# A change to a kernel

A Trainium2 kernel in raw Bass. Each change is traced through the code before it is run; then its result is given, and at the end why.

## The inputs

From the reference program:

~~~python
D_MODEL = 1024
BATCH = 1
SEQ = 256
DEPTH = 2
PLE_DIM = 256
HEAD_DIM = 64
DIFF_HEADS = 4
DSA_HEADS = 8
IDX_HEADS = 8
IDX_DIM = 64
TOPK_MAX = 256
N_GROUPS = 4
EXPERTS_PER_GROUP = 8
TOP_K_IN_GROUP = 2
D_EXPERT = 256
ROPE_THETA = 500000.0
ROT_DIM = HEAD_DIM // 4
Q_BLOCK = 128
LN_EPS = 1e-5
NEG_INF = -1e30
ALPHA = (2 * DEPTH) ** 0.25
BETA = (8 * DEPTH) ** -0.25
DIFF_WIDTH = DIFF_HEADS * 2 * HEAD_DIM
DSA_WIDTH = DSA_HEADS * HEAD_DIM
SPLIT_SIZES = (DIFF_WIDTH, DIFF_WIDTH, DIFF_WIDTH, DSA_WIDTH, DSA_WIDTH, DSA_WIDTH,
               IDX_HEADS * IDX_DIM, IDX_DIM, IDX_HEADS, D_MODEL, D_MODEL)
W_IN_COLS = sum(SPLIT_SIZES)
MLA_HEADS = 8
MLA_Q_RANK = 256
MLA_KV_RANK = 128
MLA_NOPE = 64
MLA_ROPE = 32
MLA_V = 64
MOBA_HEADS = 8
MOBA_HEAD_DIM = 64
MOBA_BLOCK = 256
MOBA_TOPK = 3
MOBA_Q_CHUNK = 32
RET_HEADS = 4
RET_QK_DIM = 64
RET_V_DIM = 128
RET_CHUNK = 128
RET_THETA = 10000.0
PARTIAL_ROPE_DIV = 4
ATTN_Q_BLOCK = 128
D_FF = 4 * D_MODEL
NORM_EPS = 1e-6
def setup_inputs(seed=0):
    out = dict(first_inputs(seed))
    for name, value in second_inputs(seed + 1).items():
        if name != "x":
            out[name + "_2"] = value
    return out
def setup_inputs(seed=0):
    import zlib
    import numpy as np
    out = dict(_drawn_inputs(seed))
    spreads = {}
    factors = {'diff_subln_g': 6.784,
     'b_route_group': 3.896,
     'b_route_expert': 4.376,
     'attn_norm_2': 2.962,
     'mla_q_norm_2': 8.0,
     'mla_kv_norm_2': 8.0,
     'ret_gn_w_2': 6.491,
     'ret_gn_b_2': 6.42,
     'final_norm_2': 7.451,
     'mlp_norm_2': 5.239}
    for name, (base, spread) in spreads.items():
        noise = np.random.default_rng([zlib.crc32(name.encode()), seed]).standard_normal(out[name].shape)
        drawn = base * np.exp(spread * noise) if base else spread * noise
        out[name] = __import__('jax').numpy.asarray(drawn.astype(out[name].dtype))
    for name, factor in factors.items():
        out[name] = (out[name] * factor).astype(out[name].dtype)
    return out
~~~

## The kernel

This version passes the check below. Parts that the changes do not touch are left out, as marked.

~~~python
import math
from contextlib import ExitStack
import numpy as np
import concourse.bass as bass
from concourse import mybir
F32 = mybir.dt.float32
F32R = mybir.dt.float32r
I32 = mybir.dt.int32
U32 = mybir.dt.uint32
ALU = mybir.AluOpType
ACT = mybir.ActivationFunctionType
AX = mybir.AxisListType
P = 128
S = 256
T = S // P
# ... lines 16 to 35 left out
W2 = dict(zip(("cq", "ckv", "kr", "mq", "mk", "mv", "rq", "rk", "rv", "rg", "g0", "g1", "g2"),
# ... lines 37 to 42 left out
SLOTS = 2 * S
WORDS = DEPTH * (D * (W1["gb"] + D) + 2 * 512 * D + D * D + D * (NG + NE) + 256 * D + D * D + NE * 3 * D * DE
                 + D * (W2["g2"] + D) + 256 * 768 + P * 1024 + 3 * 512 * D + D * D + 2 * D * DFF)
def offsets(table):
    at, out = 0, {}
    for name, n in table:
# ... lines 49 to 54 left out
         ("ret_gn_w_2", 4), ("ret_gn_b_2", 4))]
COL_AT, COL_N = offsets([((n, l), m) for n, l, m in COLS])
ROWS = [(n, l) for l in range(DEPTH) for n in ("ln1_g", "ln1_b", "ln2_g", "ln2_b", "small")] + [("final_norm_2", None)]
SMALL = ["b_route_group", "b_route_expert", "diff_lambda"]
# ... lines 59 to 64 stand in the diff
C1_AT, C1_N = offsets(C1_TABLE)
C2_AT, C2_N = offsets(C2_TABLE)
C3_N = SLOTS
CX_AT = {n: (C_N + a, m) for at in (C1_AT, C2_AT) for n, (a, m) in at.items()} | C_AT
def width(spec):
    return sum(kt * (c1 - c0) for _, _, _, kt, c0, c1 in spec)
def pos_of(i):
    return ((i % 2) + 2 * (i // 4)) * 2 + (i // 2) % 2
class Step:
    def __init__(self, kind, **fields):
        self.kind = kind
# ... lines 76 to 78 left out
class Plan:
# ... lines 80 to 87 left out
        self.spare, self.pace, self.lead, self.todo = [], 1, 0, []
# ... lines 89 to 91 left out
    def add(self, kind, **fields):
        s = Step(kind, **fields)
        self.steps.append(s)
        return s
    def bank(self, owner):
        self.owner.append(owner)
        return len(self.owner) - 1
# ... lines 99 to 101 left out
    def use(self, what, owner):
        self.owners.setdefault(what, []).append(owner)
        return len(self.owners[what]) - 1
    def now(self, what):
        return len(self.owners[what]) - 1
# ... lines 107 to 112 left out
    def fill(self, n=1):
        for _ in range(min(n, len(self.todo))):
            self.todo.pop(0)()
# ... lines 116 to 167 left out
    def wide(self, w, name, l, c, c0, n, src, owner="act", row=None, **fields):
# ... lines 169 to 194 left out
    def turn(self, name, l, n, width_, **fields):
        for g in range(0, n, 4):
            owner = self.either()
            self.add("turn", name=name, l=l, g=g // 4, first=g, n=min(4, n - g), w=width_, owner=owner, u=self.bank(owner), **fields)
# ... lines 199 to 202 left out
    def turn_split(self, name, l, n, at=0, between=None, **fields):
        pairs = range(2 * at, 2 * at + n, 2)
        if name in FLAT:
            for j in range(2):
                self.add("flat_split", name=name, l=l, j=j, **fields)
            return
        if name not in ("ln1", "ln2", "at0", "o2"):
            for j in pairs:
                self.add("turn_split", name=name, l=l, j=j // 2, n=min(2, 2 * at + n - j), u=self.bank("dve"), **fields)
            return
        for a in range(0, len(pairs), 2):
            for f in self.turn_steps(name, l, 4, at=pairs[a] // 2, **fields):
                f()
            if a == 0 and between is not None:
                between()
    def turn_steps(self, name, l, n, at=0, **fields):
        pairs = range(2 * at, 2 * at + n, 2)
        def turned(j):
            self.add("turn_split", name=name, l=l, j=j // 2, n=2, u=self.bank("dve" if j // 2 % 2 else "act"), **fields)
# ... lines 222 to 224 left out
    def gates(self, w, l, g, c0, src):
        use = self.use("GT", "dve")
        def block(j):
            i = self.take((w, (l,), 0, KD, c0 + 256 * j, c0 + 256 * (j + 1)))
            self.add("gate", l=l, g=g, c=j, i=i, u=self.bank("act"), src=src, use=use)
            self.release(i)
        return [lambda j=j: block(j) for j in range(4)]
    def branch(self, w, l, src, g, fa):
        gt, xt = self.now("GT"), self.now("XT")
        def block(h):
            i = self.take((w, (l,), 0, 4, 512 * h, 512 * (h + 1)))
            self.add("branch", l=l, src=src, g=g, c=h, i=i, u=[self.bank("dve"), self.bank("dve")], fa=fa, gt=gt, xt=xt)
            self.release(i)
        return [lambda h=h: block(h) for h in range(2)]
# ... lines 239 to 241 left out
    def attend(self, att, l, heads, fills, between=None, pre=0):
        scp, p = self.use("scp", "act"), self.use("P", "pe")
        self.add("scores", name=att, l=l, t=0, scp=scp)
        self.add("soft", name=att, l=l, t=0, p=p, scp=scp)
        if att != "diff":
            self.add("share", name=att, l=l, t=0)
        self.fill(pre)
        if between is not None:
            between()
        if att == "diff":
            self.add("mix", name=att, l=l, t=0)
        self.fill(fills[0])
        scp = self.use("scp", "act")
        self.add("scores", name=att, l=l, t=1, scp=scp)
        self.turn_p(att, l, 0, heads, p)
        p = self.use("P", "pe")
        self.add("soft", name=att, l=l, t=1, p=p, scp=scp)
        if att == "diff":
            self.add("mix", name=att, l=l, t=1)
        o = self.use("O", "pe" if att == "diff" else "dve")
        evict = "dve" if att == "diff" else "act"
        self.add("weighted", name=att, l=l, t=0, u=self.bank(evict), pt=self.now("PT"), o=o)
        if att != "diff":
            self.add("share", name=att, l=l, t=1)
        self.fill(fills[1])
        self.turn_p(att, l, 1, heads, p)
        self.fill(fills[2])
        self.add("weighted", name=att, l=l, t=1, u=self.bank(evict), pt=self.now("PT"), o=o)
    def turn_p(self, att, l, t, heads, p):
        nk = t + 1
        pt = self.use("PT", "pe")
        groups = 1 if att == "ret" or (att == "diff" and t == 0) else 2
        per = heads // groups * nk
        for g in range(groups):
            for first in range(0, per, 4):
                owner = "act" if att == "diff" else self.either()
                self.add("turn_p", name=att, l=l, t=t, g=g, first=g * per + first, n=min(4, per - first), owner=owner,
                         ends=g == groups - 1 and first + 4 >= per, u=self.bank(owner), p=p, pt=pt)
    def first_layer(self, l):
        src = ("x", l)
# ... lines 282 to 338 left out
        fa = self.use("FA", "pe")
# ... lines 340 to 345 left out
        fa = self.use("FA", "pe")
# ... lines 347 to 413 left out
        o, scp, xr = self.use("O", "dve"), self.use("scp", "dve"), self.use("FA", "pe")
# ... lines 415 to 466 left out
        last = len(self.specs) - 1
# ... lines 468 to 483 left out
    def second_layer(self, l):
        w, src = "w_in_2", ("attn", l)
# ... lines 486 to 512 left out
        fa = self.use("FA", "pe")
# ... lines 514 to 526 left out
        if l:
            self.columns(w, "mv", l, W2["mv"], 512, src)
            self.turn("QT", l, 16, 96)
        self.columns(w, "rv", l, W2["rv"], 512, src)
        if l == 0:
            self.turn("QT", l, 16, 96)
        self.add("rope", name="mq", l=l)
        self.add("scaled", l=l)
# ... lines 535 to 552 stand in the diff
        def mla_out():
            fa = self.use("FA", "pe")
            self.turn_split("o0", l, 4, o=self.now("O"), fa=fa)
# ... lines 556 to 577 stand in the diff
        self.fill(9)
        blocks = self.branch("w_branch_ret_2", l, "o2", "g2", fa)
        blocks[0]()
        self.add("merged", l=l, stage=2, last="o2", h=0, fa=None)
        blocks[1]()
        fa = self.use("FA", "pe")
# ... lines 584 to 589 left out
        self.turn_split("mlp", l, 4, xt=xt)
# ... lines 591 to 593 left out
        scp = self.use("scp", "dve")
# ... lines 595 to 621 left out
        self.turned, self.gathered = {}, {}
# ... lines 623 to 630 left out
class Signal:
    def __init__(self, sem, key, table, by=1):
        self.sem, self.key, self.table, self.by, self.n = sem, key, table, by, 0
        self.known = ("walked",) in table
    def inc(self, *names):
        self.n += self.by
        for name in names:
            self.table[self.key, name] = self.n
        return self.sem, self.by
# ... lines 640 to 646 left out
    def wait_ge(self, signal, *name):
        self.reach(signal, signal.at(name) if name else signal.n)
# ... lines 649 to 652 left out
def build(nc, plan, table, wts, rows, cols, consts, pos, x0, x0T, pT, out):
    ctx = ExitStack()
    with ctx:
        def sb(name, *shape, dt=F32):
            return ctx.enter_context(nc.sbuf_tensor(name, [P, *shape], dt))
        def signal(name, by=1):
            return Signal(ctx.enter_context(nc.semaphore(name)), name, table, by)
        pe_done, act_done, dve_done, pool_done = (signal(f"{n}_done") for n in ("pe", "act", "dve", "pool"))
# ... lines 661 to 664 left out
        cst_in, pos_in, cst1_in, rows_in, cols_in, x_in, cst2_in, cst3_in = (
# ... lines 666 to 675 left out
        FA = sb("FA", 4096, dt=F32R)
# ... lines 677 to 679 left out
        QKT = A[:, 5120:9216]
        V = sb("V", 4096)
        SC = sb("SC", 8, S)
        PT = sb("PT", 8, 2, P)
        O = sb("O", T, 512)
# ... lines 685 to 687 left out
        TMP2 = sb("TMP2", 1536)
# ... lines 689 to 712 left out
        PTF = PT[:, :, :, :].rearrange("p h k q -> p (h k q)")
# ... lines 714 to 726 left out
        scp = ctx.enter_context(nc.psum_tensor("scp", [P, 8, S], F32))
        bank = [ctx.enter_context(nc.psum_tensor(f"bank{i}", [P, 512], F32)) for i in range(4)]
# ... lines 729 to 733 left out
        def const(name):
            a, n = CX_AT[name]
            return CST[:, a:a + n]
# ... lines 737 to 758 left out
        def freed(what, use):
            return done[plan.owners[what][use]]
# ... lines 761 to 773 left out
        IT = QKT[:, 0:5 * S].rearrange("p (k s) -> p k s", k=5)
# ... lines 775 to 777 left out
        KT = QKT[0:96, 8 * S:16 * S].rearrange("p (k s) -> p k s", k=8)
        MT = QKT[:, 0:8 * S].rearrange("p (k s) -> p k s", k=8)
        RT = QKT[:, 8 * S:12 * S].rearrange("p (k s) -> p k s", k=4)
# ... lines 781 to 808 left out
        rq = [TMP2[:, j * 512:(j + 1) * 512].rearrange("p (m s) -> p m s", m=2) for j in range(2)]
# ... lines 810 to 816 left out
        STAGED = {"sq": SST, "dq": DST[:, :, 0:512], "dk": DST[:, :, 512:1024],
                  "dv": VT[:, :, 512:1024], "sv": VT[:, :, 0:512], "cq": CS, "mq": MST[:, :, 0:512], "mk": MST[:, :, 512:1024],
                  "mv": VT[:, :, 512:1024], "rv": VT[:, :, 1024:1536], "rq": RST}
        OF = O[:, :, :].rearrange("p t c -> p (t c)").rearrange("p (k s) -> p k s", k=4)
        TURNED = {"IT": (IST, IT), "ST": (SST, ST), "DT": (DST, DT), "QT": (QS, QT), "KT": (KS, KT), "MT": (MST, MT), "RT": (RST, RT)}
        HEADS = {"idx": (8, lambda i: half(IT, i), lambda i: IT[64 * (i % 2):64 * (i % 2) + 64, 4, :]),
                 "diff": (8, lambda i: half(DT, i), lambda i: half(DT, 8 + i)),
                 "dsa": (8, lambda i: half(ST, i), lambda i: half(ST, 8 + i)),
                 "mla": (8, lambda i: QT[:, i, :], lambda i: KT[:, i, :]),
                 "moba": (8, lambda i: half(MT, i), lambda i: half(MT, 8 + i)),
                 "ret": (4, lambda i: half(RT, i), lambda i: half(RT, 4 + i))}
        PROBS = {"diff": (4, P, lambda i: SC[:, pos_of(2 * i), :], lambda i, k: VT[:, k, 512 + i * P:512 + (i + 1) * P]),
                 "dsa": (8, 64, lambda i: SC[:, pos_of(i), :], lambda i, k: VT[:, k, i * 64:(i + 1) * 64]),
# ... lines 830 to 835 stand in the diff
                 "ct": (CTS, lambda t, c: CS[:, t, c * P:(c + 1) * P]),
                 **{n: (XT, lambda t, c: H[:, t, c * P:(c + 1) * P]) for n in ("ln1", "ln2", "at0", "at2")},
                 **{n: (XT, lambda t, c: X[:, t, c * P:(c + 1) * P]) for n in ("attn", "mlp")}}
        SCALED = {"oa": lambda l, c: col("diff_subln_g", l, 0), "attn": lambda l, c: col("attn_norm_2", l, c), "at2": lambda l, c: col("attn_norm_2", l, c),
# ... lines 840 to 848 left out
        ROPE = {"iq": (IST.rearrange("p t (h d) -> p t h d", d=64), 10, 0, 8),
# ... lines 850 to 856 left out
        IOTA = TMP2[:, 512:1024]
# ... lines 858 to 860 left out
        def fa_free_or_xt(eng, s):
            what, use = ("XT", s.xt) if SPLIT[s.name][0] is XT else ("FA", s.fa)
            eng.wait_ge(freed(what, use - 1), what, use - 1)
# ... lines 864 to 877 left out
        def overflow_pool(e, l, yes):
            with e.If(yes > 0):
# ... lines 880 to 890 left out
                nc.gpsimd.tensor_tensor(var, var, const("nhalf")[:, 0:T], ALU.pow).then_inc(*over[l]["pool"].inc(("pow", l)))
# ... lines 892 to 932 left out
        def overflow_scalar(e, l, yes):
            with e.If(yes > 0):
                act, o_act = Waiter(e), over[l]["act"]
                act.wait_ge(dve_done, "normed", "ln2", l, 1)
                for x in range(NE):
# ... lines 938 to 942 left out
                    nc.scalar.copy(CB[x % 2], bank[(3 * x + 2) % 4][:, 0:S]).then_inc(*o_act.inc(("bank", 3 * x + 2), ("CB", x)))
                act.wait_ge(over[l]["dve"], "end", l)
        def overflow_vector(e, l, yes):
            with e.If(yes > 0):
# ... lines 947 to 956 left out
                for x in range(NE):
                    g, u_, sg = fm(3 * x), fm(3 * x + 1), SG[x % 2]
                    dve.wait_ge(over[l]["act"], "SG", x)
                    nc.vector.scalar_tensor_tensor(sg, sg, 1.0, g, ALU.add, ALU.mult).then_inc(*o_dve.inc(("bank", 3 * x)))
                    dve.wait_ge(over[l]["pe"], "bank", 3 * x + 1)
                    dve.wait_ge(o_dve)
                    nc.vector.scalar_tensor_tensor(sg, sg, 0.5, u_, ALU.mult, ALU.mult).then_inc(*o_dve.inc(("bank", 3 * x + 1)))
                    dve.wait_ge(over[l]["act"], "CB", x)
                    dve.wait_ge(o_dve)
                    nc.vector.tensor_tensor(HG[x % 2], sg, CB[x % 2].unsqueeze(1).broadcast_to([P, 2, S]), ALU.mult).then_inc(
# ... lines 967 to 1013 left out
        def tensor_program(e):
            pe = Waiter(e)
            def mm(dst, lhsT, rhs, start, stop):
                return nc.tensor.matmul(dst, lhsT, rhs, start=start, stop=stop)
# ... lines 1018 to 1037 left out
            def scp_free(use):
                if use:
                    pe.wait_ge(freed("scp", use - 1), "scp", use - 1)
            def turned(name, l):
                for u in plan.turned[name, l]:
                    pe.wait_ge(emptied(u), "bank", u)
# ... lines 1044 to 1046 left out
            for s in plan.steps:
# ... lines 1048 to 1097 left out
                elif s.kind == "turn":
# ... lines 1099 to 1106 left out
                    last.then_inc(*pe_done.inc(("bank", u), ("turned", s.name, l, s.g)))
                elif s.kind == "turn_split":
# ... lines 1109 to 1127 left out
                    else:
                        pe.wait_ge(dve_done, "weighted", OUT_OF[s.name], l, 1)
# ... lines 1130 to 1132 left out
                    names = [("bank", u), ("turned", s.name, l, s.j)]
                    if s.name in OUT_OF and s.j == 1:
                        names.append(("O", s.o))
                    last.then_inc(*pe_done.inc(*names))
                elif s.kind == "scores":
                    heads, q_of, k_of = HEADS[s.name]
                    t, kl = s.t, P * (s.t + 1)
                    for name in SCORED[s.name]:
                        turned(name, l)
                    scp_free(s.scp)
                    for h in range(heads):
# ... lines 1144 to 1157 stand in the diff
                    for j in range(s.first, s.first + s.n):
                        last = nc.tensor.transpose(bank[u % 4][:, (j - s.first) * P:(j - s.first + 1) * P],
                                                   p_at(j // nk)[:, j % nk * P:(j % nk + 1) * P], ident)
                    last.then_inc(*pe_done.inc(("bank", u), *([("P", s.p)] if s.ends else [])))
# ... lines 1162 to 1168 stand in the diff
                        for c in range(heads // 2):
                            for k in range(nk):
                                for h in (2 * c, 2 * c + 1):
                                    j, at = h * nk + k, 64 * (h % 2)
                                    last = mm(bank[u % 4][at:at + 64, c * P:(c + 1) * P], v_at(h, k), PTF[:, j * P:(j + 1) * P],
                                              k == 0, k == nk - 1)
                        last.then_inc(*pe_done.inc(("bank", u), ("PT", s.pt), ("attended", s.name, l, s.t)))
# ... lines 1176 to 1183 stand in the diff
                    spread(bank[u % 4][:, 0:292], "small", l, 0, 292).then_inc(*pe_done.inc(("bank", u)))
                elif s.kind in ("ple", "q_up"):
                    w = halves(i)
# ... lines 1187 to 1201 left out
                elif s.kind == "kv_up":
# ... lines 1203 to 1208 left out
                    last.then_inc(*pe_done.inc(("bank", u), *([("read", i), ("FA", s.fa)] if s.c == 3 else [])))
# ... lines 1210 to 1215 left out
                elif s.kind == "ranks":
# ... lines 1217 to 1219 left out
                    pe.wait_ge(cst1_in, "all")
# ... lines 1221 to 1230 left out
                    mm(b[:, 96:128], rt[0:NE, 4:5].broadcast_to([NE, P]), const("before")[0:NE, 0:NE], True, True).then_inc(*pe_done.inc(("bank", u)))
                elif s.kind == "gather":
# ... lines 1233 to 1238 left out
                    last.then_inc(*pe_done.inc(("bank", u), ("gather", l, s.c), *([("FA", s.fa)] if s.c == KD - 1 else [])))
# ... lines 1240 to 1287 left out
                elif s.kind == "residual":
# ... lines 1289 to 1293 left out
                    last.then_inc(*pe_done.inc(("FA", s.fa)))
# ... lines 1295 to 1339 left out
        def vector_program(e):
# ... lines 1341 to 1380 left out
            for s in plan.steps:
# ... lines 1382 to 1469 left out
                elif s.kind == "rope":
                    st, heads, lo, hw = ROPE[s.name]
# ... lines 1472 to 1475 left out
                    if s.name == "kr":
                        dve.wait_ge(cst2_in, "all")
# ... lines 1478 to 1501 left out
                    nc.vector.tensor_copy(prm, bank[u % 4][:, 0:292]).then_inc(*dve_done.inc(("bank", u)))
# ... lines 1503 to 1510 left out
                elif s.kind == "index":
                    n = index_n[l, t] = index_n.get((l, t), -1) + 1
                    kl = P * (t + 1)
# ... lines 1514 to 1528 left out
                    elif n == 8 or n == INDEX_STEPS - 1:
                        nc.vector.tensor_tensor(dg, dg, const("caus"), ALU.add).then_inc(*dve_done.inc(*names))
# ... lines 1531 to 1536 left out
                elif s.kind == "soft":
                    kl = P * (t + 1)
# ... lines 1539 to 1542 left out
                    for g in range(2):
                        h = slice(4 * g, 4 * g + 4)
                        v = scp[:, h, m0:kl]
                        dve.wait_ge(pe_done, "scores", s.name, l, t, g)
                        if s.name == "dsa":
                            dve.wait_ge(dve_done, "index", l, t, INDEX_STEPS - 1)
                        nc.vector.tensor_tensor(v, v, mask.unsqueeze(1).broadcast_to([P, 4, kl - m0]), ALU.add).then_inc(*dve_done.inc())
                        dve.wait_ge(dve_done)
                        nc.vector.tensor_reduce(mx[:, h], scp[:, h, 0:kl], AX.X, ALU.max).then_inc(*dve_done.inc())
# ... lines 1552 to 1554 left out
                elif s.kind == "share":
                    kl = P * (t + 1)
                    for g in range(2):
# ... lines 1558 to 1562 left out
                        nc.vector.tensor_tensor(p4, p4, rz.unsqueeze(2).broadcast_to([P, 4, kl]), ALU.mult).then_inc(
                            *dve_done.inc(("share", s.name, l, t, g)))
                elif s.kind == "mix":
                    kl, w1, rz = P * (t + 1), sm[:, 56:64], rzs[t]
# ... lines 1567 to 1571 left out
                    for h in range(4):
                        p0, p1 = pos_of(2 * h), pos_of(2 * h + 1)
                        x1, x0_ = SC[:, p1, 0:kl], SC[:, p0, 0:kl]
                        nc.vector.tensor_scalar(x1, x1, w1[:, p1:p1 + 1], None, ALU.mult).then_inc(*dve_done.inc())
                        dve.wait_ge(dve_done)
# ... lines 1577 to 1590 stand in the diff
                    dve.wait_ge(pe_done, "bank", u)
                    if s.name == "QT":
                        dve.wait_ge(dve_done, "k_pe", l)
                    nc.vector.tensor_copy(dst, bank[u % 4][0:w, 0:s.n * P]).then_inc(*dve_done.inc(("bank", u)))
                elif s.kind == "turn_p" and s.owner == "dve":
                    dve.wait_ge(pe_done, "bank", u)
                    dve.wait_ge(freed("PT", s.pt - 1), "PT", s.pt - 1)
                    nc.vector.tensor_copy(PTF[:, s.first * P:(s.first + s.n) * P], bank[u % 4][:, 0:s.n * P]).then_inc(
# ... lines 1599 to 1604 left out
                elif s.kind == "weighted" and s.name in ("diff", "ret"):
                    dve.wait_ge(pe_done, "bank", u)
                    dve.wait_ge(freed("O", s.o - 1), "O", s.o - 1)
                    if s.name in ("diff", "ret"):
                        ob = OB[t]
                        nc.vector.tensor_copy(ob, bank[u % 4][:, :].rearrange("p (h d) -> p h d", h=4)).then_inc(*dve_done.inc(("bank", u)))
# ... lines 1611 to 1622 left out
                elif s.kind in ("turn_split", "shifted_split"):
# ... lines 1624 to 1655 left out
                    elif s.name in SCALED:
                        dve.wait_ge(act_done, s.name, l, s.j)
                        dve.wait_ge(cols_in, "all")
# ... lines 1659 to 1689 left out
                elif s.kind == "columns":
                    dve.wait_ge(cols_in, "all")
# ... lines 1692 to 1835 left out
                    nc.vector.tensor_copy(OFF[:, :], b[:, 96:128]).then_inc(*dve_done.inc(("bank", u)))
# ... lines 1837 to 1902 left out
                    nc.vector.tensor_copy(WSL, bank[u % 4][:, 0:NE]).then_inc(*dve_done.inc(("bank", u), ("slot_weights", l)))
# ... lines 1904 to 1942 left out
                    nc.vector.tensor_tensor(r3, r3, const("ret").unsqueeze(2).broadcast_to([P, T * 8, 64]), ALU.mult).then_inc(
                        *dve_done.inc(("scale_r", l)))
# ... lines 1945 to 1949 left out
                elif s.kind == "mlp_up":
                    hi, lo = (v[:, 2 * s.c:2 * s.c + 2, :] for v in UT)
                    for m in range(2):
# ... lines 1953 to 1955 left out
                        nc.vector.tensor_tensor(ru[s.c % 2][:, m, :], ru[s.c % 2][:, m, :], b_[:, 0:S], ALU.add).then_inc(
# ... lines 1957 to 1959 left out
                    nc.vector.tensor_tensor(lo, rq[s.c % 2], hi.bitcast(F32), ALU.subtract).then_inc(*dve_done.inc(("mlp_up", l, s.q, s.c)))
# ... lines 1961 to 1992 left out
        def scalar_program(e):
            act = Waiter(e)
            first = {}
            def fa_free(fa):
                act.wait_ge(freed("FA", fa - 1), "FA", fa - 1)
            e.dma_start(XR[:, 0:4, :], x0T[:, 0:4, :]).then_inc(*xt_in[0].inc(("all",)))
            e.dma_start(CST[:, 0:C_N], consts[0:P * C_N].rearrange("(p n) -> p n", p=P)).then_inc(*cst_in.inc(("all",)))
            e.dma_start(posi[:, :], pos).then_inc(*pos_in.inc(("all",)))
            def x_high(h):
                act.wait_ge(xt_in[h], "all")
                nc.scalar.copy(XT[0][:, 4 * h:4 * h + 4, :], XR[:, 4 * h:4 * h + 4, :]).then_inc(*act_done.inc(("x0", h)))
            x_high(0)
            for s in plan.steps:
                l, i, u, t = s.l, s.i, s.u, s.t
                if s.kind == "split":
                    hi = WS[s.m % PAIRS][0]
                    for k in range(2):
# ... lines 2010 to 2015 left out
                        nc.scalar.copy(hi[:, c], buffers[s.buffer][:, c]).then_inc(*hi_done.inc(("half", i, k)))
                    if i == 0:
                        x_high(1)
                elif s.kind == "wide" and s.name == "ple_gate" and s.h:
                    c0, n = PARTS[s.c]
                    for t in range(T):
                        act.wait_ge(pe_done, "bank", u[t])
                        if s.c == 0:
                            act.wait_ge(dve_done, "router", l, t)
                            act.wait_ge(freed("O", s.tg - 1), "O", s.tg - 1)
                        else:
                            act.wait_ge(dve_done, "gated_ple", l, s.c - 1)
                        nc.scalar.activation(O[:, t, 0:n], bank[u[t] % 4][:, s.n - n:s.n], ACT.Tanh, scale=0.5).then_inc(
                            *act_done.inc(("bank", u[t]), ("ple_gate", l, s.c, t)))
                elif s.kind == "wide" and s.name == "iq" and s.h:
                    for t in range(T):
                        act.wait_ge(pe_done, "bank", u[t])
                        b = bank[u[t] % 4]
                        if s.c == 0:
                            nc.scalar.copy(IST[:, t, 0:IQ], b[:, 0:IQ]).then_inc(*act_done.inc(("bank", u[t]), ("iq", l, 1)))
                        else:
                            for dst, c0, c1 in ((IST[:, t, IQ:576], 0, 576 - IQ), (IST[:, t, 576:640], 512 - IQ, 576 - IQ),
                                                (IW[:, t, :], 576 - IQ, IQ)):
                                nc.scalar.copy(dst, b[:, c0:c1]).then_inc(*act_done.inc(("bank", u[t]), ("ik", l, 0)))
# ... lines 2040 to 2054 left out
                elif s.kind == "rows":
                    act.wait_ge(rows_in, "all")
                    nc.scalar.copy(PR[:, :], RAW).then_inc(*act_done.inc(("rows",)))
# ... lines 2058 to 2060 left out
                elif s.kind == "relu":
                    kl = P * (t + 1)
                    what = ("PT", "P")[t]
                    act.wait_ge(pe_done, "scores", "idx", l, t, 1)
                    act.wait_ge(freed(what, s.rl - 1), what, s.rl - 1)
                    nc.scalar.activation(RL[t][:, :, 0:kl], scp[:, :, 0:kl], ACT.Relu, scale=0.125).then_inc(
                        *act_done.inc(("relu", l, t), ("scp", s.scp)))
                elif s.kind == "soft":
                    kl = P * (t + 1)
                    for g in range(2):
                        act.wait_ge(dve_done, "nb", s.name, l, t, g)
                        act.wait_ge(freed("P", s.p - 1), "P", s.p - 1)
                        for h in range(4 * g, 4 * g + 4):
# ... lines 2074 to 2079 stand in the diff
                    if s.name == "QT":
                        act.wait_ge(dve_done, "k_pe", l)
                    nc.scalar.copy(turn_dst(s), bank[u % 4][0:w, 0:s.n * P]).then_inc(*act_done.inc(("bank", u)))
                elif s.kind == "turn_p" and s.owner == "act":
                    act.wait_ge(pe_done, "bank", u)
                    act.wait_ge(freed("PT", s.pt - 1), "PT", s.pt - 1)
                    nc.scalar.copy(PTF[:, s.first * P:(s.first + s.n) * P], bank[u % 4][:, 0:s.n * P]).then_inc(*act_done.inc(("bank", u)))
                elif s.kind == "weighted" and s.name in FLAT.values():
                    act.wait_ge(pe_done, "bank", u)
                    act.wait_ge(freed("O", s.o - 1), "O", s.o - 1)
                    nc.scalar.copy(OF[:, :, t * P:(t + 1) * P], bank[u % 4][:, :].rearrange("p (k s) -> p k s", k=4)).then_inc(
                        *act_done.inc(("bank", u), ("weighted", s.name, l, t)))
                elif s.kind == "flat_split":
                    act.wait_ge(act_done, "weighted", FLAT[s.name], l, 1)
                    fa_free(s.fa)
                    nc.scalar.copy(OTS[0][:, 2 * s.j:2 * s.j + 2, :], OF[:, 2 * s.j:2 * s.j + 2, :]).then_inc(
                        *act_done.inc((s.name, l, s.j)))
                elif s.kind in ("turn_split", "shifted_split"):
                    hi = SPLIT[s.name][0][0][:, 2 * s.j:2 * s.j + s.n, :]
                    name = (s.name, l, s.j)
                    if s.name in SHIFTED:
# ... lines 2101 to 2104 left out
                        if s.kind == "turn_split":
                            act.wait_ge(pe_done, "bank", u)
                            act.wait_ge(cols_in, "all")
# ... lines 2108 to 2123 left out
                        nc.scalar.copy(hi, Y.rearrange("p (c s) -> p c s", c=s.n)).then_inc(*act_done.inc(name))
                    elif s.name in SCALED:
                        act.wait_ge(pe_done, "bank", u)
                        act.wait_ge(cols_in, "all")
# ... lines 2128 to 2131 left out
                    else:
                        act.wait_ge(pe_done, "bank", u)
                        fa_free_or_xt(act, s)
                        nc.scalar.copy(hi, bank[u % 4][:, 0:s.n * S].rearrange("p (c s) -> p c s", c=s.n)).then_inc(*act_done.inc(name))
# ... lines 2136 to 2138 left out
                elif s.kind == "gate":
                    act.wait_ge(pe_done, "bank", u)
                    act.wait_ge(freed("GT", s.use - 1), "GT", s.use - 1)
                    nc.scalar.activation(GT[:, 2 * s.c:2 * s.c + 2, :], fm(u), ACT.Tanh, scale=0.5).then_inc(
                        *act_done.inc(("bank", u), ("gate", s.g, l, s.c)))
                elif s.kind == "merged":
                    for j in (2 * s.h, 2 * s.h + 1):
                        act.wait_ge(dve_done, "branch", s.last, l, j)
                        if s.h:
                            fa_free(s.fa)
                        nc.scalar.copy(MGS[s.h][0][:, 2 * (j % 2):2 * (j % 2) + 2, :], MG[:, 2 * j:2 * j + 2, :]).then_inc(
                            *act_done.inc(("merged", s.stage, l, j)))
                elif s.kind == "load_p":
                    act.wait_ge(p_in[l], "all")
                    if l:
                        act.wait_ge(pe_done, "moe", l - 1)
                    nc.scalar.copy(PTS[0], TMP2[:, 0:512].rearrange("p (k s) -> p k s", k=2)).then_inc(*act_done.inc(("p", l)))
# ... lines 2156 to 2167 left out
                elif s.kind == "ple_out":
                    act.wait_ge(pe_done, "bank", u)
                    act.wait_ge(freed("GT", s.gt - 1), "GT", s.gt - 1)
                    nc.scalar.copy(PW[:, :, s.c * 256:(s.c + 1) * 256], tm(u, 256)).then_inc(*act_done.inc(("bank", u), ("ple", l, s.c)))
# ... lines 2172 to 2183 left out
                elif s.kind == "tokens_of" and s.e == 0:
# ... lines 2185 to 2188 left out
                    nc.scalar.copy(XE[0][:, 4 * s.h:4 * s.h + 4, 0:CAP], XG[:, 4 * s.h:4 * s.h + 4, 0:CAP]).then_inc(
                        *act_done.inc(("tokens", l, 0, s.h)))
                elif s.kind == "tokens_of":
# ... lines 2192 to 2198 left out
                    nc.scalar.copy(XE[s.e % 2][:, :, 0:CAP], XG[:, :, bass.ds(first[s.e], CAP)]).then_inc(*act_done.inc(("tokens", l, s.e)))
# ... lines 2200 to 2205 left out
                elif s.kind == "expert" and s.c:
                    act.wait_ge(pe_done, "bank", u)
                    nc.scalar.copy(SE[s.e % 2], bank[u % 4][:, 0:DE]).then_inc(*act_done.inc(("bank", u), ("SE", l, s.e)))
                elif s.kind == "halved":
                    act.wait_ge(dve_done, "embedded", l, t)
                    fa_free(s.fa)
                    nc.scalar.copy(XS[0][:, t, :], X[:, t, :]).then_inc(*act_done.inc(("halved", l, t)))
                elif s.kind == "x_hi":
                    fa_free(s.fa)
                    act.wait_ge(dve_done, "normed", "ln1", l, 1)
                    for t in range(T):
                        nc.scalar.copy(XS[0][:, t, :], H[:, t, :]).then_inc(*act_done.inc(("xs", l, t)))
# ... lines 2218 to 2228 left out
                elif s.kind == "q_up":
                    act.wait_ge(pe_done, "bank", u)
                    nc.scalar.copy(QS[:, :, s.c * 256:(s.c + 1) * 256], tm(u, 256)).then_inc(*act_done.inc(("bank", u), ("q_up", l, s.c)))
                elif s.kind == "kv_up":
                    v4 = tm(u, 256).rearrange("p t (h d) -> p t h d", h=2)
                    act.wait_ge(pe_done, "bank", u)
                    for t in range(T):
                        nc.scalar.copy(KS4[:, t, 2 * s.c:2 * s.c + 2, 0:64], v4[:, t, :, 0:64]).then_inc(*act_done.inc())
                        nc.scalar.copy(VT[:, t, s.c * P:(s.c + 1) * P].rearrange("p (h d) -> p h d", h=2), v4[:, t, :, 64:128]).then_inc(
# ... lines 2238 to 2241 left out
                elif s.kind == "mlp_up":
# ... lines 2243 to 2247 left out
                    for m in range(2):
                        act.wait_ge(pe_done, "bank", u[m])
                        nc.scalar.copy(r_[:, m, :], bank[u[m] % 4][:, S:2 * S]).then_inc(*act_done.inc(("low_up", l, s.q, s.c, m)))
# ... lines 2251 to 2261 left out
                elif s.kind == "final":
                    for c in range(2):
                        act.wait_ge(dve_done, "out", 1, c)
                        e.dma_start(out[1][:, 512 * c:512 * c + 512], H[:, 1, 512 * c:512 * c + 512]).then_inc(*out_done[1].inc(("all",)))
                    act.wait_ge(out_done[1], "all")
        @block.gpsimd
        def gpsimd_program(e):
            pool = Waiter(e)
            def power(groups, base, name):
                var = sm[:, base:base + 2 * groups].rearrange("p (g c) -> p g c", c=2)[:, :, 1]
                pool.wait_ge(cst_in, "all")
                pool.wait_ge(dve_done, "var", *name)
                nc.gpsimd.tensor_tensor(var, var, const("nhalf")[:, 0:groups], ALU.pow).then_inc(*pool_done.inc(("pow", *name)))
            for s in plan.steps:
                l, t = s.l, s.t
                if s.kind == "late_loads":
# ... lines 2278 to 2284 stand in the diff
                    e.dma_start(X[:, :, :], x0).then_inc(*x_in.inc(("all",)))
                elif s.kind == "scale_x":
                    pool.wait_ge(x_in, "all")
                    nc.gpsimd.tensor_scalar(X[:, :, :], X[:, :, :], ALPHA, None, ALU.mult).then_inc(*pool_done.inc(("X", l)))
                elif s.kind == "weighted" and s.name in ("diff", "ret"):
                    power(4, 64, ("weighted", s.name, l, t))
# ... lines 2291 to 2305 left out
                elif s.kind == "overflow":
                    pool.wait_ge(dve_done, "normed", "ln2", l, 1)
                    overflow_pool(e, l, yes)
                elif s.kind == "load_c2":
# ... lines 2310 to 2315 stand in the diff
                    if n >= 0:
                        pool.wait_ge(dve_done, "mlp_up", l, n // 4, n % 4)
                    nc.gpsimd.tensor_tensor(rq[s.c % 2], ru[s.c % 2], ru[s.c % 2], ALU.mult).then_inc(*pool_done.inc(("squared", l, s.q, s.c)))
    table["walked",] = True
def constants():
# ... lines 2321 to 2323 left out
    c["caus"] = np.where(q[None, :] <= q[:, None], 0.0, NEG)
    gamma = 1.0 - 2.0 ** (-5.0 - np.arange(4))
    at = np.arange(S, dtype=np.float64)[:, None]
    ret = np.concatenate([gamma ** at, gamma ** -at * 0.125], 1)
    c["ret"] = ret.reshape(T, P, 8).transpose(1, 0, 2).reshape(P, -1)
    def inv(dim, theta):
        return (np.float32(1.0) / (np.float32(theta) ** (np.arange(0, dim, 2, dtype=np.float32) / np.float32(dim)))).astype(np.float32)
    c["invf"] = np.broadcast_to(inv(16, 500000.0), (P, 8))
    for dim, theta in ((16, 500000.0), (32, 500000.0), (64, 10000.0)):
        ang = (np.arange(S, dtype=np.float32)[:, None] * inv(dim, theta)[None, :]).astype(np.float32).astype(np.float64)
        co, si = np.cos(ang), np.sin(ang)
        c[f"c{dim}"] = np.concatenate([co, co], 1).reshape(T, P, dim).transpose(1, 0, 2).reshape(P, -1)
        c[f"s{dim}"] = np.concatenate([-si, si], 1).reshape(T, P, dim).transpose(1, 0, 2).reshape(P, -1)
# ... lines 2337 to 2347 stand in the diff
    from concourse import mybir as _mybir
    from concourse.bass_utils import run_bass_kernel_spmd as _run
    a = {k: _np.asarray(v) for k, v in inputs.items()}
    arrays = {}
    arrays["consts"] = constants()
    arrays["pos"] = _np.ascontiguousarray(a["positions"].reshape(T, P).T)
    x = a["x"].reshape(S, D)
    arrays["x0"] = _np.ascontiguousarray(x.reshape(T, P, D).transpose(1, 0, 2))
    arrays["x0T"] = _np.ascontiguousarray(x.T.reshape(KD, P, S).transpose(1, 0, 2))
    p = a["p"].reshape(DEPTH, S, 256)
    arrays["pT"] = _np.ascontiguousarray(p.transpose(0, 2, 1).reshape(DEPTH, 2, P, S).transpose(0, 2, 1, 3))
# ... lines 2359 to 2367 left out
        build(nc, plan, table, out=out, **args)
# ... lines 2369 to 2371 left out
    table = {}
# ... lines 2373 to 2386 left out
~~~

## The check

Each version is built for the chip and then run in the instruction-level simulator with its race detector on. The run must end, and the outputs must be finite and agree with the reference within bounds. A version can fail by a data race, a semaphore race, a deadlock, NaN or inf, wrong values, a read of memory that it has not written, or a refusal by the build. The simulator fills memory that was never written with NaN and refuses most reads of bytes that still belong to an earlier tile.

## Change 1, to the kernel above

~~~diff
--- before.py
+++ after.py
@@ -59,6 +59,7 @@
 C_TABLE = [("ident", 128), ("caus", 128), ("invf", 8), ("iota8", 8), ("nhalf", 8)]
 C1_TABLE = [("before", 128), ("one", 1), ("sid", NE)]
 C3_TABLE = [("iota", SLOTS)]
+C4_TABLE = [("keep", P)]
 C2_TABLE = [("ret", T * 8), ("c16", 2 * 16), ("s16", 2 * 16), ("c32", 2 * 32), ("s32", 2 * 32),
             ("c64", 2 * 64), ("s64", 2 * 64)]
 C_AT, C_N = offsets(C_TABLE)
@@ -535,18 +536,19 @@
         blocks = self.wide(w, "rq", l, 0, W2["rq"], 512, src, xt=xt)
         blocks[0]()
         blocks[1]()
+        self.turn("KT", l, 16, 96)
         self.turn_split("at2", l, KD, xt=self.use("XT", "pe"))
         src = ("at2", l)
-        self.turn("KT", l, 16, 96)
-        self.add("rope", name="rq", l=l)
-        self.add("scale_r", l=l)
+        def rotated():
+            self.add("rope", name="rq", l=l)
+            self.add("scale_r", l=l)
         def ret_gate(j):
             i = self.take((w, (l,), 0, KD, W2["rg"] + 256 * j, W2["rg"] + 256 * (j + 1)))
             self.add("ret_gate", l=l, c=j, i=i, u=self.bank("dve"), src=src)
             self.release(i)
         self.todo.extend(self.gates(w, l, "g0", W2["g0"], src))
         self.todo.extend([lambda: ret_gate(0), lambda: ret_gate(1)])
-        self.attend("mla", l, 8, (2, 1, 1))
+        self.attend("mla", l, 8, (2, 1, 1), rotated)
         self.turn("MT", l, 16, P)
         self.fill(1)
         self.turn("RT", l, 8, P)
@@ -556,22 +558,18 @@
             self.todo.extend(self.branch("w_branch_mla_2", l, "o0", "g0", fa))
             self.todo.extend(self.gates(w, l, "g1", W2["g1"], src))
         self.attend("moba", l, 8, (2, 2, 1), mla_out)
+        scp, pt = self.use("scp", "dve"), self.use("PT", "pe")
+        self.add("scores_t", l=l, scp=scp)
+        self.add("decay", l=l, scp=scp, pt=pt)
+        self.fill(1)
+        fa = self.use("FA", "pe")
+        self.turn_split("o1", l, 4, o=self.now("O"), fa=fa)
+        self.todo.extend(self.branch("w_branch_moba_2", l, "o1", "g1", fa))
+        self.todo.extend(self.gates(w, l, "g2", W2["g2"], src))
+        o = self.use("O", "pe")
         for t in range(T):
-            p = self.use("P", "pe")
-            scp = self.use("scp", "dve")
-            self.add("scores", name="ret", l=l, t=t, scp=scp)
-            self.add("decay", l=l, t=t, scp=scp, p=p)
-            if t == 0:
-                self.fill(1)
-                fa = self.use("FA", "pe")
-                self.turn_split("o1", l, 4, o=self.now("O"), fa=fa)
-                self.todo.extend(self.branch("w_branch_moba_2", l, "o1", "g1", fa))
-                self.todo.extend(self.gates(w, l, "g2", W2["g2"], src))
-                o = self.use("O", "pe")
             self.fill(1)
-            self.turn_p("ret", l, t, 4, p)
-            self.fill(1)
-            self.add("weighted", name="ret", l=l, t=t, u=self.bank("dve"), pt=self.now("PT"), o=o)
+            self.add("weighted", name="ret", l=l, t=t, u=self.bank("dve"), pt=pt, o=o)
         self.fill(len(self.todo) - 2)
         fa = self.use("FA", "pe")
         self.turn_split("o2", l, 4, o=o, fa=fa)
@@ -830,6 +828,8 @@
                  "mla": (8, 64, lambda i: SC[:, pos_of(i), :], lambda i, k: VT[:, k, i * 64:(i + 1) * 64]),
                  "moba": (8, 64, lambda i: SC[:, pos_of(i), :], lambda i, k: VT[:, k, 512 + i * 64:512 + (i + 1) * 64]),
                  "ret": (4, P, lambda i: SC[:, pos_of(i), :], lambda i, k: VT[:, k, 1024 + i * P:1024 + (i + 1) * P])}
+        KEEP = TMP2[:, 1024:1024 + P]
+        RETS = [PTF[:, 0:1024].rearrange("p (h s) -> p h s", h=4), PTF[:, 1024:1536].rearrange("p (h s) -> p h s", h=4)]
         SCALE = {"diff": 0.125, "dsa": 0.125, "mla": 96 ** -0.5, "moba": 0.125}
         SPLIT = {"oa": (OTS, lambda t, c: O[:, t, c * P:(c + 1) * P]), "ob": (OTS, None), "o0": (OTS, None), "o1": (OTS, None),
                  "o2": (OTS, lambda t, c: O[:, t, c * P:(c + 1) * P]),
@@ -1144,14 +1144,19 @@
                         last = mm(scp[:, pos_of(h), 0:kl], q_of(h)[:, t * P:(t + 1) * P], k_of(h)[:, 0:kl], True, True)
                         if h % 4 == 3:
                             last.then_inc(*pe_done.inc(("scores", s.name, l, t, h // 4)))
+                elif s.kind == "scores_t":
+                    heads, q_of, k_of = HEADS["ret"]
+                    turned("RT", l)
+                    scp_free(s.scp)
+                    for k in range(T):
+                        for h in range(heads):
+                            last = mm(scp[:, 4 * k + pos_of(h), 0:S - k * P], k_of(h)[:, k * P:(k + 1) * P], q_of(h)[:, k * P:S], True, True)
+                        last.then_inc(*pe_done.inc(("scores", "ret", l, k)))
                 elif s.kind == "turn_p":
                     heads, _, p_at, _ = PROBS[s.name]
                     nk = s.t + 1
                     if s.name == "diff":
                         pe.wait_ge(dve_done, "mixed", l, s.t, 1 if s.t and not s.g else 3)
-                    elif s.name == "ret":
-                        pe.wait_ge(dve_done, "decay", l, s.t)
-                        pe.wait_ge(act_done, "rv", l, 1)
                     else:
                         pe.wait_ge(dve_done, "share", s.name, l, s.t, s.g)
                     bank_free(u)
@@ -1162,7 +1167,12 @@
                 elif s.kind == "weighted":
                     heads, vw, _, v_at = PROBS[s.name]
                     nk = s.t + 1
-                    turned(("turn_p", s.name, s.t), l)
+                    if s.name == "ret":
+                        pe.wait_ge(dve_done, "decay", l, s.t)
+                        if s.t:
+                            pe.wait_ge(act_done, "decay", l)
+                    else:
+                        turned(("turn_p", s.name, s.t), l)
                     pe.wait_ge(act_done, VALUES[s.name][0], l, VALUES[s.name][1])
                     bank_free(u)
                     if s.name in FLAT.values():
@@ -1176,8 +1186,9 @@
                         continue
                     for h in range(heads):
                         for k in range(nk):
-                            j = h * nk + k
-                            last = mm(bank[u % 4][:, h * vw:(h + 1) * vw], PTF[:, j * P:(j + 1) * P], v_at(h, k), k == 0, k == nk - 1)
+                            j, q0 = h * nk + k, (s.t - k) * P
+                            probs = RETS[k][:, pos_of(h), q0:q0 + P] if s.name == "ret" else PTF[:, j * P:(j + 1) * P]
+                            last = mm(bank[u % 4][:, h * vw:(h + 1) * vw], probs, v_at(h, k), k == 0, k == nk - 1)
                     last.then_inc(*pe_done.inc(("bank", u), ("PT", s.pt), ("attended", s.name, l, s.t)))
                 elif s.kind == "lambda":
                     bank_free(u)
@@ -1577,14 +1588,12 @@
                         nc.vector.scalar_tensor_tensor(x0_, x0_, rz[:, p0:p0 + 1], x1, ALU.mult, ALU.add).then_inc(
                             *dve_done.inc(("mixed", l, t, h)))
                 elif s.kind == "decay":
-                    kl = P * (t + 1)
-                    dve.wait_ge(pe_done, "scores", "ret", l, t, 0)
-                    dve.wait_ge(freed("P", s.p - 1), "P", s.p - 1)
-                    if t:
-                        nc.vector.tensor_copy(SC[:, 0:4, 0:P], scp[:, 0:4, 0:P]).then_inc(*dve_done.inc())
-                    nc.vector.scalar_tensor_tensor(SC[:, 0:4, t * P:kl], const("caus").unsqueeze(1).broadcast_to([P, 4, P]), -1.0,
-                                                   scp[:, 0:4, t * P:kl], ALU.is_ge, ALU.mult).then_inc(
-                                                       *dve_done.inc(("decay", l, t), ("scp", s.scp)))
+                    dve.wait_ge(cst2_in, "all")
+                    dve.wait_ge(freed("PT", s.pt - 1), "PT", s.pt - 1)
+                    for k in range(T):
+                        dve.wait_ge(pe_done, "scores", "ret", l, k)
+                        nc.vector.tensor_tensor(RETS[k][:, :, 0:P], scp[:, 4 * k:4 * k + 4, 0:P], KEEP.unsqueeze(1).broadcast_to([P, 4, P]),
+                                                ALU.mult).then_inc(*dve_done.inc(("decay", l, k), ("scp", s.scp)))
                 elif s.kind == "turn" and s.owner == "dve":
                     w = s.w
                     dst = turn_dst(s)
@@ -2074,6 +2083,9 @@
                             ins = nc.scalar.activation(SC[:, h, 0:kl], scp[:, h, 0:kl], ACT.Exp, bias=nb[t][:, h:h + 1],
                                                        scale=SCALE[s.name], accum_out=zs[t][:, h:h + 1])
                         ins.then_inc(*act_done.inc(("exp", s.name, l, t, g), *([("scp", s.scp)] if g else [])))
+                elif s.kind == "decay":
+                    act.wait_ge(dve_done, "decay", l, 0)
+                    nc.scalar.copy(RETS[0][:, :, P:S], scp[:, 0:4, P:S]).then_inc(*act_done.inc(("decay", l)))
                 elif s.kind == "turn" and s.owner == "act":
                     w = s.w
                     act.wait_ge(pe_done, "bank", u)
@@ -2278,7 +2290,7 @@
                     pool.wait_ge(act_done, "iq", 0, 1)
                     e.dma_start(CST[:, C_N:C_N + C1_N], consts[P * C_N:P * (C_N + C1_N)].rearrange("(p n) -> p n", p=P)).then_inc(
                         *cst1_in.inc(("all",)))
-                    e.dma_start(IOTA, consts[P * (C_N + C1_N + C2_N):].rearrange("(p n) -> p n", p=P)).then_inc(*cst3_in.inc(("all",)))
+                    e.dma_start(IOTA, consts[P * (C_N + C1_N + C2_N):P * (C_N + C1_N + C2_N + C3_N)].rearrange("(p n) -> p n", p=P)).then_inc(*cst3_in.inc(("all",)))
                     for h in range(2):
                         e.dma_start(RAW[64 * h:64 * h + 64, :], rows.rearrange("r (q c) -> (r q) c", q=4)).then_inc(*rows_in.inc(("all",)))
                     e.dma_start(PC[:, :], cols).then_inc(*cols_in.inc(("all",)))
@@ -2310,6 +2322,7 @@
                     pool.wait_ge(pe_done, "moe", DEPTH - 1)
                     e.dma_start(CST[:, C_N:C_N + C2_N], consts[P * (C_N + C1_N):P * (C_N + C1_N + C2_N)].rearrange("(p n) -> p n", p=P)).then_inc(
                         *cst2_in.inc(("all",)))
+                    e.dma_start(KEEP, consts[P * (C_N + C1_N + C2_N + C3_N):].rearrange("(p n) -> p n", p=P)).then_inc(*cst2_in.inc(("all",)))
                 elif s.kind == "mlp_up":
                     pool.wait_ge(act_done, "relu_up", l, s.q, s.c)
                     n = 4 * s.q + s.c - 2
@@ -2337,11 +2350,12 @@
     c["iota8"] = np.broadcast_to(np.arange(8), (P, 8))
     c["nhalf"] = np.full((P, 8), -0.5)
     c["before"] = q[:, None] < q[None, :]
+    c["keep"] = q[:, None] <= q[None, :]
     c["iota"] = np.broadcast_to(np.arange(SLOTS), (P, SLOTS))
     c["one"] = np.ones((P, 1))
     c["sid"] = (q % CAP)[:, None] + CAP * np.arange(NE)[None, :]
     return np.concatenate([np.concatenate([np.asarray(c[n], np.float32).reshape(P, m) for n, m in table], 1).reshape(-1)
-                           for table in (C_TABLE, C1_TABLE, C2_TABLE, C3_TABLE)])
+                           for table in (C_TABLE, C1_TABLE, C2_TABLE, C3_TABLE, C4_TABLE)])
 def kernel(**inputs):
     import numpy as _np
     import concourse.bacc as _bacc
~~~

### Trace

1. Hunks in order.
- New `C4_TABLE`, "keep", 128 columns.
- `self.turn("KT", ...)` goes ahead of the at2 split. `rope` "rq" and `scale_r` move into `rotated`, the `between` of mla attention.
- The ret loop becomes one `scores_t`, one `decay`, and two `weighted` steps. There is no P use and no `turn_p`.
- `KEEP` = TMP2[1024:1152]. `RETS` = PTF[0:1024] as 4x256 and PTF[1024:1536] as 4x128.
- PE gains `scores_t`, loses the ret waits in `turn_p`, and ret `weighted` reads `RETS`.
- DVE `decay` is rewritten, and ACT gains a `decay` copy.
- Pool bounds the iota slice and adds a KEEP DMA on `cst2_in`.
- `constants()` gains "keep".

2. Constants. The packing order is C, C1, C2, C3, C4. Iota is now read over exactly `C3_N` = 512 words per partition, matching IOTA's 512 columns. KEEP reads the tail, 128 words per partition, matching 1024:1152 inside TMP2's 1536. The boolean becomes float32 in `np.asarray(c[n], np.float32)`.

3. Two DMAs now increment `cst2_in`. Could the "all" wait be met by a mixture? Assuming the usual step of 16, `inc` sets the table entry to the running total, 16 and then 32. Once walked, the table gives 32 to every wait on "all", including the one of rope "kr". Both full increments are needed to reach 32, so either completion order is harmless.

4. PSUM layout of `scores_t`. `pos_of(0..3)` gives 0, 2, 1, 3. For k=0 the slots are 0..3, each 1 KiB: banks 0 and 1 of scp, 256 columns each. For k=1 the slots are 4..7, banks 2 and 3, 128 columns each. Do two row tiles meet in one bank? Heads 0 and 2 use the lower row half and share slots 0,1, one bank. Heads 1 and 3 use the upper half and share slots 2,3. The k=1 case repeats this in banks 2,3. Every matmul is start and stop, so a bit clear by the neighbouring head destroys no open sum. Matmuls complete in program order, so the increment on h=3 covers all four.

5. Mathematics. The stationary operand is k block k, 64x128; the moving operand is q from k*128 to 256. The output is keys on partitions, queries on columns. Keep is `q[:, None] <= q[None, :]`, key <= query, which is right for the transposed diagonal. k=0: columns 0:128 are the diagonal for query tile 0, and columns 128:256 are queries 128..255 against keys 0..127, unmasked. k=1: columns 0:128 are the diagonal of tile 1.

6. `weighted` by hand.
- t=0, k=0: q0=0, RETS[0] columns 0:128.
- t=1, k=0: q0=128, RETS[0] columns 128:256.
- t=1, k=1: q0=0, RETS[1] columns 0:128.

Each is [128 keys, 128 queries] against v [128,128], contracting over keys. Head positions match on both sides through `pos_of(h)`. The slices stay inside 1024 and 512 words.

7. Synchronisation of RETS. DVE waits on `freed("PT", s.pt - 1)`; `pt` was taken just after moba attention, so the previous use is moba t=1, whose PE `weighted` carries the final ("PT") count. ACT writes RETS[0][:, :, P:S] after `act.wait_ge(dve_done, "decay", l, 0)`, and DVE passed the PT wait before that, so the order carries over. PE t=0 waits for DVE decay 0 and reads only its half. PE t=1 waits for DVE decay 1 and `pe.wait_ge(act_done, "decay", l)`. Both `weighted` steps name ("PT", pt), and the table keeps the last, so a later writer waits for t=1.

8. Do ACT and DVE collide in PSUM? ACT reads slots 0..3 only after DVE decay 0 is complete; DVE's other operation reads slots 4..7. The banks are disjoint.

9. `("scp", s.scp)` is incremented only by DVE, though ACT also reads scp. Can the next scores overwrite it early? The next scp step on PE follows ret `weighted` t=1 in the step list, and that one made PE wait for ACT's decay. The ACT read is therefore ordered. The name is put on both DVE operations, and the later count stands.

10. Removed waits. The P wait goes with the SC write it protected. The `act_done "rv", l, 1` wait in `turn_p` is gone; `weighted` still waits through `VALUES[s.name]`. That table's ret entry is not printed. The cst2 wait precedes KEEP's read. The scores wait stands per k, and ACT inherits k=0's through DVE.

11. Queue counts, taking the todo list as empty before mla. Six entries enter; mla fills 2+1+1 and then 1, leaving ret_gate(1). `mla_out` adds two branch blocks and four g1 gates: 7. Moba fills 5, leaving g1 gates 2 and 3. `fill(1)` leaves one. So the mla branch, which frees FA, stands before the o1 split; no cycle there. Adding the moba branch and g2 gives 7; two loop fills leave 5, and `len(self.todo) - 2` pops 3. Two remain, as in the old order, and the moba branch is out before the o2 split asks for FA.

12. Possible wait cycle: ACT decay needs DVE decay 0, which needs PE moba t=1 and `scores_t`. ACT's eviction work for moba stands before its decay, and PE reaches `scores_t` before any ret `weighted`. There is no backward edge.

13. The moved rope and `scale_r` run on DVE after mla share t=0, still before `turn("RT")`. RST is not turned until then in the step list. The scratch of rope is in omitted lines; a clash with SC or other attention data cannot be shown. KT's turn takes KS before at2's XT split, with no printed dependence on at2.

14. KEEP's lifetime. It is written after `pe.wait_ge(pe_done, "moe", DEPTH - 1)` and must last through both second layers. Printed TMP2 users are `rq` at 0:1024, IOTA at 512:1024 and load_p at 0:512; none touches 1024:1152. Omitted users cannot be excluded.

15. Operand rules. DVE has one PSUM input and one SBUF broadcast input, ACT reads PSUM and writes SBUF, and Pool only issues a DMA. The Trainium skill's PSUM page allows VectorE and ScalarE to read PSUM and at most one PSUM tensor input per VectorE instruction. All legal.

16. Weighing. No printed line gives a certain fault. The riskiest new access is ACT's read of scp and write of RETS[0], closed by PE's wait on ACT's decay before t=1. The remaining risk is an unseen alias of TMP2[1024:1152] or of rope's scratch. The forecast is that the version passes.

Verdict before the run: it passes the check (chance of passing: 77 in 100).

### Result

The version passed the check. It also gave the right result on a Trainium2 chip.

## Why change 1 passed

A near version failed with a data race:

~~~text
PsumBankConflict: PSUM bank conflict (core 0): Activation READ(scp) and the earlier DVE READ(scp) both use PSUM bank 0, partitions 0-31, and nothing orders them: the earlier instruction is DVE instruction #1410 and engine Activation is only synchronized with DVE instructions through #1407.
Prior Instruction I-18448 : DVE TensorTensor wait:S[pe_done]>=648 out=[dt.float32@PT_set:[[2048, 128], [256, 4], [1, 128]]] in=[dt.float32@scp_set:[[2048, 128], [256, 4], [1, 128]], dt.float32@TMP2_set+1024:[[1536, 128], [0, 4], [1, 128]]] op=AluOpType.mult  update:S[dve_done]++1
[cut]
~~~

From that version to this one:

~~~diff
--- before.py
+++ after.py
@@ -2085,6 +2085,5 @@
                         ins.then_inc(*act_done.inc(("exp", s.name, l, t, g), *([("scp", s.scp)] if g else [])))
                 elif s.kind == "decay":
-                    act.wait_ge(pe_done, "scores", "ret", l, 0)
-                    act.wait_ge(freed("PT", s.pt - 1), "PT", s.pt - 1)
+                    act.wait_ge(dve_done, "decay", l, 0)
                     nc.scalar.copy(RETS[0][:, :, P:S], scp[:, 0:4, P:S]).then_inc(*act_done.inc(("decay", l)))
                 elif s.kind == "turn" and s.owner == "act":
~~~

The easiest place to break was the pair of `decay` reads of `scp`. For k = 0 VectorE reads columns 0:128 of slots 0 to 3, and ScalarE copies columns 128:256 of the same slots. The bytes are disjoint, but each slot is 1 KiB and a bank 2 KiB, so both engines use banks 0 and 1. The Trainium skill's PSUM page gives the deciding rule: two engines on one bank and quadrant at once collide, two reads included. `act.wait_ge(dve_done, "decay", l, 0)` puts the ScalarE copy after the k = 0 multiply. The later k = 1 multiply reads slots 4 to 7, banks 2 and 3, so it may overlap the copy.

The near version waited on `pe_done` for the scores and on `freed("PT", s.pt - 1)`. Both order the copy after earlier work, neither after that multiply. Its message names the pair: "Activation READ(scp) and the earlier DVE READ(scp)", bank 0, DVE instruction #1410, with Activation synchronized only through #1407. The printed multiply reads `scp` and `TMP2_set+1024`, which is `KEEP`. Dropping the two old waits loses nothing, since VectorE passed its scores and PT waits before raising "decay". The near version on a chip is not run.

The trace in hindsight. Steps 7 and 8 decided it: step 8 names the shared slots, the wait behind VectorE's k = 0 multiply, and the disjoint banks of k = 1. Step 16 credits the wrong line: it says the ScalarE read of `scp` is "closed by PE's wait on ACT's decay before t=1". That wait protects TensorE's read of `RETS[0]` and the reuse of `scp`; the bank conflict is closed by `act.wait_ge(dve_done, "decay", l, 0)`. Step 14 is false in "It is written after `pe.wait_ge(pe_done, "moe", DEPTH - 1)`": the printed wait is `pool.wait_ge(pe_done, "moe", DEPTH - 1)`. The queue counts of step 11 (6, 1, 7, 2, 1, 7, 5, 2) hold. Steps 10, 13 and 14 rested partly on left-out lines (`VALUES`, rope's scratch, other users of `TMP2`); the result settles those for this version.

To carry over. When a PSUM tile's evacuation is split between ScalarE and VectorE, map each access to its bank and quadrant and look for a wait between the two engines, even where both only read and their columns are disjoint.
